# A change to a kernel

A Trainium2 kernel in Tile. Each change is traced through the code before it is run; then its result is given, and at the end why.

## The reference

~~~python
import jax, jax.numpy as jnp
from jax import lax
import numpy as np
D_MODEL = 2048
BATCH = 1
SEQ = 512
DEPTH = 1
CHUNK = 64
D_MIX = D_MODEL
D_A = D_MIX // 2
D_B = D_MIX - D_A
GROUP_DIM = 64
N_GROUPS_A = D_A // GROUP_DIM
N_GROUPS_B = D_B // GROUP_DIM
CONV_A_WIDTH = 3
CONV_B_WIDTH = 31
D_IN = 3 * D_A + 2 * D_B
D_FF = 4 * D_MODEL
EPS = 1e-6
kernel_name = "hybrid_shortconv_conformer_conv_block"
def rms_norm(x, gain):
    xf = x.astype(jnp.float32)
    y = xf * lax.rsqrt(jnp.mean(xf * xf, axis=-1, keepdims=True) + EPS)
    return (y * gain.astype(jnp.float32)).astype(x.dtype)
def layer_norm(x, gain, bias):
    xf = x.astype(jnp.float32)
    mu = jnp.mean(xf, axis=-1, keepdims=True)
    var = jnp.mean(jnp.square(xf - mu), axis=-1, keepdims=True)
    y = (xf - mu) * lax.rsqrt(var + EPS)
    return (y * gain.astype(jnp.float32) + bias.astype(jnp.float32)).astype(x.dtype)
def causal_dwconv(u, w):
    k, c = w.shape
    return lax.conv_general_dilated(
        u, w[:, None, :].astype(u.dtype),
        window_strides=(1,),
        padding=[(k - 1, 0)],
        dimension_numbers=("NWC", "WIO", "NWC"),
        feature_group_count=c,
    )
def setup_inputs(seed: int = 0) -> dict:
    key = jax.random.key(seed)
    ks = jax.random.split(key, 16)
    f32 = jnp.float32
    def normal(k, shape, scale):
        return jax.random.normal(k, shape, f32) * scale
    def gain(k, n):
        return jnp.ones((DEPTH, n), f32) + normal(k, (DEPTH, n), 0.02)
    return {
        "x": normal(ks[0], (BATCH, SEQ, D_MODEL), 1.0),
        "mix_pre_gain": gain(ks[1], D_MODEL),
        "w_in": normal(ks[2], (DEPTH, D_MODEL, D_IN), D_MODEL ** -0.5),
        "conv_a_w": normal(ks[3], (DEPTH, CONV_A_WIDTH, D_A), CONV_A_WIDTH ** -0.5),
        "conv_b_w": normal(ks[4], (DEPTH, CONV_B_WIDTH, D_B), CONV_B_WIDTH ** -0.5),
        "conv_b_bias": normal(ks[5], (DEPTH, D_B), 0.02),
        "ln_b_gain": gain(ks[6], D_B),
        "ln_b_bias": normal(ks[7], (DEPTH, D_B), 0.02),
        "w_out": normal(ks[8], (DEPTH, D_MIX, D_MODEL), D_MIX ** -0.5),
        "mix_post_gain": gain(ks[9], D_MODEL),
        "mlp_pre_gain": gain(ks[10], D_MODEL),
        "w_up": normal(ks[11], (DEPTH, D_MODEL, D_FF), D_MODEL ** -0.5),
        "w_down": normal(ks[12], (DEPTH, D_FF, D_MODEL), D_FF ** -0.5),
        "mlp_post_gain": gain(ks[13], D_MODEL),
    }
def reference(x, mix_pre_gain, w_in, conv_a_w, conv_b_w, conv_b_bias, ln_b_gain,
              ln_b_bias, w_out, mix_post_gain, mlp_pre_gain, w_up, w_down,
              mlp_post_gain):
    h = x
    for l in range(DEPTH):
        u = rms_norm(h, mix_pre_gain[l])
        p = jnp.einsum("bsd,de->bse", u, w_in[l])
        b_gate, c_gate, v_a, val_b, gate_b = jnp.split(
            p, [D_A, 2 * D_A, 3 * D_A, 3 * D_A + D_B], axis=-1)
        y_a = b_gate * causal_dwconv(c_gate * v_a, conv_a_w[l])
        g = val_b * jax.nn.sigmoid(gate_b)
        g = causal_dwconv(g, conv_b_w[l]) + conv_b_bias[l].astype(g.dtype)
        y_b = jax.nn.silu(layer_norm(g, ln_b_gain[l], ln_b_bias[l]))
        mixed = jnp.concatenate([y_a, y_b], axis=-1)
        o = jnp.einsum("bse,ed->bsd", mixed, w_out[l])
        h = h + rms_norm(o, mix_post_gain[l])
        m = rms_norm(h, mlp_pre_gain[l])
        z = jnp.square(jax.nn.relu(jnp.einsum("bsd,df->bsf", m, w_up[l])))
        z = jnp.einsum("bsf,fd->bsd", z, w_down[l])
        h = h + rms_norm(z, mlp_post_gain[l])
    return h
_drawn_inputs = setup_inputs
def setup_inputs(seed=0):
    import zlib
    import numpy as np
    out = dict(_drawn_inputs(seed))
    spreads = {}
    factors = {'conv_b_bias': 3.24,
     'ln_b_gain': 5.826,
     'ln_b_bias': 7.285,
     'mix_post_gain': 3.732,
     'mlp_pre_gain': 13.362,
     'mlp_post_gain': 17.156}
    for name, (base, spread) in spreads.items():
        noise = np.random.default_rng([zlib.crc32(name.encode()), seed]).standard_normal(out[name].shape)
        drawn = base * np.exp(spread * noise) if base else spread * noise
        out[name] = __import__('jax').numpy.asarray(drawn.astype(out[name].dtype))
    for name, factor in factors.items():
        out[name] = (out[name] * factor).astype(out[name].dtype)
    return out
~~~

## The kernel

This version passes the check below.

~~~python
from collections import deque
from contextlib import ExitStack
import concourse.bass as bass
import concourse.tile as tile
from concourse import mybir
from concourse._compat import with_exitstack
F32 = mybir.dt.float32
F32R = mybir.dt.float32r
AF = mybir.ActivationFunctionType
ALU = mybir.AluOpType
P = 128
S = 512
TOK = S // 2
D = 2048
DA = 1024
FF = 8192
EPS = 1e-6
KT = D // P
HALF = KT // 2
WCOLS = HALF * P
TAPS_A = 3
TAPS_B = 31
NB = DA // P
N_UP = FF // P
CHUNK = HALF
N_CHUNK = N_UP // CHUNK
START = 4
UP_PLAIN = 8
MT_B, MT_C, MT_V, MT_VAL, MT_GATE = (i * NB for i in range(5))
_PAR = {}
_at = 0
for _name, _n in (
    ("mix_pre_gain", KT),
    ("conv_a_w", TAPS_A * NB),
    ("conv_b_w", TAPS_B * NB),
    ("conv_b_bias", NB),
    ("ln_b_gain", NB),
    ("ln_b_bias", NB),
    ("mix_post_gain", KT),
    ("mlp_pre_gain", KT),
    ("mlp_post_gain", KT),
):
    _PAR[_name] = _at
    _at += _n
N_PAR = _at
@with_exitstack
def encoder_block(ctx: ExitStack, tc: tile.TileContext, x, par, w_in, w_out, w_up, w_down, out):
    nc = tc.nc
    pool = lambda name, bufs, **kw: ctx.enter_context(tc.tile_pool(name=name, bufs=bufs, **kw))
    const = pool("const", 1)
    stats = pool("stats", 2)
    tmp = pool("tmp", 9)
    raws = pool("raws", 6)
    slots = pool("slots", 42)
    psum = pool("psum", 7, space=bass.MemoryType.PSUM)
    psum_stat = pool("psum_stat", 1, space=bass.MemoryType.PSUM)
    dram = pool("dram", 1, space=bass.MemoryType.DRAM)
    ctx.enter_context(tc.manual_schedule())
    serial = iter(range(1 << 20))
    new = lambda p, shape, dt, tag: p.tile(shape, dt, name=f"{tag}_{next(serial)}", tag=tag)
    scratch = lambda cols=S: new(tmp, [P, cols], F32, "tmp")
    slot = lambda shape, dt=F32: new(slots, shape, dt, "slot")
    bank = lambda cols=S: new(psum, [P, cols], F32, "bank")
    par_sb = const.tile([P, N_PAR], F32, name="par_sb")
    nc.scalar.dma_start(par_sb[:, :KT], par[:, :KT])
    col = lambda name, i: par_sb[:, _PAR[name] + i : _PAR[name] + i + 1]
    ones = const.tile([P, P], F32, name="ones")
    nc.gpsimd.memset(ones, 1.0)
    eps = const.tile([P, 1], F32, name="eps")
    nc.gpsimd.memset(eps, EPS)
    def split(value, hi, lo, gain=None):
        if gain is None:
            nc.scalar.activation(hi, value, AF.Copy)
            nc.vector.tensor_tensor(lo, value, hi.bitcast(F32), op=ALU.subtract)
        else:
            nc.scalar.activation(hi, value, AF.Copy, scale=gain)
            nc.vector.scalar_tensor_tensor(
                out=lo, in0=value, scalar=gain, in1=hi.bitcast(F32), op0=ALU.mult, op1=ALU.subtract
            )
    def split_pair(value, gain=None):
        t = slot([P, 2, S], F32R)
        split(value, t[:, 0, :], t[:, 1, :], gain)
        return t
    class Stationary:
        def __init__(self):
            self.ahead = 1
            self.sources, self.raw, self.jobs, self.high, self.parts = [], [], [], [], []
            self.taken = 0
        def source(self, ap):
            self.sources.append(ap)
            return len(self.sources) - 1
        def load(self, upto):
            while len(self.raw) < min(upto, len(self.sources)):
                t = new(raws, [P, WCOLS], F32, "raw")
                nc.sync.dma_start(t, self.sources[len(self.raw)])
                self.raw.append(t)
        def get(self, n):
            self.load(n + 1)
            return self.raw[n]
        def pieces(self, count):
            assert not self.raw and not self.parts
            for n in range(count):
                self.raw.append(new(raws, [P, WCOLS], F32, "raw"))
                self.high.append(None)
                self.parts.append((slot([P, WCOLS], F32R), slot([P, WCOLS], F32R)))
            raw, parts = list(self.raw), list(self.parts)
            def load(i):
                c = slice(i * 2 * P, (i + 1) * 2 * P)
                for n in range(count):
                    nc.sync.dma_start(raw[n][:, c], self.sources[n][:, c])
            def cut(i):
                c = slice(i * 2 * P, (i + 1) * 2 * P)
                for n in range(count):
                    split(raw[n][:, c], *(t[:, c] for t in parts[n]))
            return load, cut
        def plain(self, ap):
            n = self.source(ap)
            self.jobs.append((lambda: self.get(n), n + 1))
        def strassen(self, l11, l12, l21, l22):
            n11, n21, n22, n12 = (self.source(a) for a in (l11, l21, l22, l12))
            s = {}
            def add(name, a, b, op=ALU.subtract):
                s[name] = slot([P, WCOLS])
                nc.vector.tensor_tensor(s[name], a, b, op=op)
            def p1():
                return self.get(n11)
            def p6():
                add("s1", self.get(n21), self.get(n22), ALU.add)
                add("s2", s["s1"], self.get(n11))
                return s["s2"]
            def p5():
                return s["s1"]
            def p2():
                return self.get(n12)
            def p7():
                add("s3", self.get(n11), self.get(n21))
                return s["s3"]
            def p4():
                add("s4", self.get(n12), s["s2"])
                return self.get(n22)
            def p3():
                return s["s4"]
            first = n11
            self.jobs += [
                (p1, 0), (p6, 0), (p5, 0), (p2, 0), (p7, first + 2), (p4, first + 4), (p3, first + 4)
            ]
        def prepare(self, upto):
            upto = min(upto, len(self.jobs))
            while len(self.parts) < upto:
                while len(self.high) < min(len(self.parts) + 2, len(self.jobs)):
                    value = self.jobs[len(self.high)][0]()
                    hi = slot([P, WCOLS], F32R)
                    nc.scalar.activation(hi, value, AF.Copy)
                    self.high.append((value, hi))
                value, hi = self.high[len(self.parts)]
                lo = slot([P, WCOLS], F32R)
                nc.vector.tensor_tensor(lo, value, hi.bitcast(F32), op=ALU.subtract)
                done = self.jobs[len(self.parts)][1]
                if done:
                    self.load(done + self.ahead)
                self.parts.append((hi, lo))
        def take(self, n, ahead):
            first = self.taken
            self.taken += n
            self.prepare(self.taken + ahead)
            got = self.parts[first : first + n]
            self.parts[first : first + n] = [None] * n
            return got
    W = Stationary()
    halves = lambda w: [w[:, h * WCOLS : (h + 1) * WCOLS] for h in range(2)]
    def plain_tiles(w, order, group=0):
        for h in range(2):
            for m in order[:group]:
                W.plain(halves(w[m])[h])
        for m in order[group:]:
            for h in halves(w[m]):
                W.plain(h)
    in_plan = [("b", j, m + j) for j in range(NB) for m in (MT_GATE, MT_VAL)]
    in_plan += [("a", j, m + j) for j in range(NB) for m in (MT_C, MT_V, MT_B)]
    plain_tiles(w_in, [m for _, _, m in in_plan], START)
    plain_tiles(w_out, list(range(KT)), START)
    plain_tiles(w_up, list(range(UP_PLAIN)), START)
    for m in range(UP_PLAIN, N_UP, 2):
        W.strassen(*halves(w_up[m]), *halves(w_up[m + 1]))
    for c in range(N_CHUNK - 1):
        for m in range(KT):
            W.plain(w_down[c, m])
    for _ in range(2):
        for m in range(KT):
            W.plain(w_down[N_CHUNK - 1, m])
    def products(ps, blocks, first=True, last=True):
        todo = []
        for (shi, slo), (mhi, mlo) in blocks:
            todo += [(shi, mlo), (slo, mhi)]
        todo += [(shi, mhi) for (shi, _), (mhi, _) in blocks]
        for n, (s, m) in enumerate(todo):
            nc.tensor.matmul(ps, s, m, start=first and n == 0, stop=last and n == len(todo) - 1)
    def block(part, b):
        return tuple(w[:, b * P : (b + 1) * P] for w in part)
    def both(pair, cols=slice(0, S)):
        return pair[:, 0, cols], pair[:, 1, cols]
    def full_tile(parts, moving):
        ps = bank()
        products(ps, [(block(parts[k // HALF], k % HALF), both(moving[k])) for k in range(KT)])
        return ps
    def k_major(n, make_moving):
        pss = [bank() for _ in range(n)]
        for k in range(KT):
            h, b = divmod(k, HALF)
            if b == 0:
                parts = W.take(n, 0)
            if HALF // 2 <= b and b - HALF // 2 < n:
                W.prepare(W.taken + b - HALF // 2 + 1)
            mhi, mlo = both(make_moving(k))
            for ps, part in zip(pss, parts):
                hi, lo = block(part, b)
                nc.tensor.matmul(ps, hi, mlo, start=k == 0, stop=False)
                nc.tensor.matmul(ps, lo, mhi, start=False, stop=False)
                nc.tensor.matmul(ps, hi, mhi, start=False, stop=k == KT - 1)
        return pss
    def column_sums(tiles, cols=S):
        ps = new(psum_stat, [P, S], F32, "sums")
        for n, t in enumerate(tiles):
            nc.tensor.matmul(ps[:, :cols], ones, t, start=n == 0, stop=n == len(tiles) - 1)
        return ps[:, :cols]
    def inverse_root(ps, count, cols=S):
        y, v = scratch(cols), scratch(cols)
        nc.scalar.activation(y, ps, AF.Abs_reciprocal_sqrt, scale=1.0 / count, bias=eps)
        nc.vector.tensor_scalar(
            out=v, in0=ps, scalar1=1.0 / count, scalar2=EPS, op0=ALU.mult, op1=ALU.add
        )
        nc.vector.scalar_tensor_tensor(out=v, in0=v, scalar=-0.5, in1=y, op0=ALU.mult, op1=ALU.mult)
        nc.vector.tensor_tensor(v, v, y, op=ALU.mult)
        r = new(stats, [P, cols], F32, "rstd")
        nc.vector.scalar_tensor_tensor(out=r, in0=v, scalar=1.5, in1=y, op0=ALU.add, op1=ALU.mult)
        return r
    class Sum:
        def __init__(self, cols=S):
            self.total, self.cols = None, cols
        def add(self, t):
            if self.total is None:
                self.total = new(stats, [P, self.cols], F32, "sum")
                nc.gpsimd.tensor_copy(self.total, t)
            else:
                nc.gpsimd.tensor_tensor(self.total, self.total, t, op=ALU.add)
        def square(self, t):
            sq = scratch(self.cols)
            nc.scalar.activation(sq, t, AF.Square)
            return sq
        def add_square(self, t):
            self.add(self.square(t))
    chains = [deque() for _ in range(3)]
    norm_steps = deque()
    def pump(n):
        while n > 0:
            ready = [c for c in chains if c]
            for c in ready:
                c.popleft()()
            n -= len(ready)
            if not any(chains[:2]) and norm_steps and norm_steps[0][0]:
                cost, f = norm_steps.popleft()
                f()
                n -= cost
            elif not ready:
                return
    def pump_sums():
        if not any(chains[:2]) and norm_steps and not norm_steps[0][0]:
            norm_steps.popleft()[1]()
    xs = {}
    def load_x(upto):
        for k in range(len(xs), min(upto, KT)):
            xs[k] = scratch()
            nc.sync.dma_start(xs[k], x[:, k * S : (k + 1) * S])
    x_sum = Sum()
    load_pieces, cut_pieces = W.pieces(START)
    def mixer_input(k):
        if k % 2 == 0 and k < HALF:
            cut_pieces(k // 2)
        load_x(k + 6)
        t = split_pair(xs[k], col("mix_pre_gain", k))
        x_sum.add_square(xs[k])
        u.append(t)
        return t
    for i in range(HALF // 2):
        load_x(min(2 * i + 1, 5))
        load_pieces(i)
        load_x(min(2 * i + 2, 5))
    nc.scalar.dma_start(par_sb[:, KT:], par[:, KT:])
    W.load(START + 2)
    u = []
    pss = k_major(START, mixer_input)
    W.ahead = 6
    x_sums = column_sums([x_sum.total])
    half_par = const.tile([P, (TAPS_B + 2) * NB], F32, name="half_par")
    half = {}
    for name, at, n in (
        ("conv_b_w", 0, TAPS_B * NB), ("ln_b_gain", TAPS_B * NB, NB), ("ln_b_bias", (TAPS_B + 1) * NB, NB)
    ):
        nc.vector.tensor_scalar(
            out=half_par[:, at : at + n], in0=par_sb[:, _PAR[name] : _PAR[name] + n],
            scalar1=0.5, scalar2=None, op0=ALU.mult,
        )
        half[name] = at
    half_col = lambda name, i: half_par[:, half[name] + i : half[name] + i + 1]
    conv_b, conv_sum = [], Sum()
    norm = {}
    def glu(j, ps_gate, ps_val):
        g = slot([P, TAPS_B - 1 + S])
        nc.gpsimd.memset(g[:, : TAPS_B - 1], 0.0)
        t, v = scratch(), scratch()
        nc.vector.tensor_tensor(t, ps_gate, norm["x"], op=ALU.mult)
        nc.scalar.activation(t, t, AF.Tanh, scale=0.5)
        nc.vector.tensor_tensor(v, ps_val, norm["x"], op=ALU.mult)
        nc.vector.scalar_tensor_tensor(
            out=g[:, TAPS_B - 1 :], in0=t, scalar=1.0, in1=v, op0=ALU.add, op1=ALU.mult
        )
        if j % 2 == 0:
            norm["conv"] = slot([P, 2, S])
        acc = norm["conv"][:, j % 2, :]
        conv_b.append(acc)
        def tap(k):
            w = half_col("conv_b_w", k * NB + j)
            if k == 0:
                nc.vector.tensor_scalar(
                    out=acc, in0=g[:, :S], scalar1=w, scalar2=col("conv_b_bias", j),
                    op0=ALU.mult, op1=ALU.add,
                )
            else:
                nc.vector.scalar_tensor_tensor(
                    out=acc, in0=g[:, k : k + S], scalar=w, in1=acc, op0=ALU.mult, op1=ALU.add
                )
        chains[j % 2].extend((lambda k=k: tap(k)) for k in range(TAPS_B))
        chains[j % 2].append(lambda: conv_sum.add(acc))
    mixed = [None] * KT
    def short_conv(j, ps_c, ps_v, ps_b):
        r = norm["x"]
        c, v, b, t = (scratch() for _ in range(4))
        cv = slot([P, TAPS_A - 1 + S])
        nc.gpsimd.memset(cv[:, : TAPS_A - 1], 0.0)
        for to, ps in ((c, ps_c), (v, ps_v), (b, ps_b)):
            nc.vector.tensor_tensor(to, ps, r, op=ALU.mult)
        def tap(k):
            w = col("conv_a_w", k * NB + j)
            if k == 0:
                nc.vector.tensor_scalar(
                    out=t, in0=cv[:, :S], scalar1=w, scalar2=None, op0=ALU.mult
                )
            else:
                nc.vector.scalar_tensor_tensor(
                    out=t, in0=cv[:, k : k + S], scalar=w, in1=t, op0=ALU.mult, op1=ALU.add
                )
        def finish():
            mixed[j] = split_pair(b)
        chains[2].append(lambda: nc.vector.tensor_tensor(cv[:, TAPS_A - 1 :], c, v, op=ALU.mult))
        chains[2].extend((lambda k=k: tap(k)) for k in range(TAPS_A))
        chains[2].append(lambda: nc.vector.tensor_tensor(b, b, t, op=ALU.mult))
        chains[2].append(finish)
    ln_sum = Sum()
    def ln_mean():
        norm["mean"] = column_sums([conv_sum.total])
    def ln_center(j):
        t = conv_b[j]
        nc.vector.scalar_tensor_tensor(
            out=t, in0=norm["mean"], scalar=-1.0 / DA, in1=t, op0=ALU.mult, op1=ALU.add
        )
        ln_sum.add_square(t)
    def ln_var():
        norm["var"] = column_sums([ln_sum.total])
    def ln_root():
        norm["ln"] = inverse_root(norm["var"], DA)
    scaled = {}
    def ln_scale(j, stage):
        t = conv_b[j]
        if stage == 0:
            nc.vector.tensor_tensor(t, t, norm["ln"], op=ALU.mult)
            nc.scalar.activation(
                t, t, AF.Identity, scale=half_col("ln_b_gain", j), bias=half_col("ln_b_bias", j)
            )
            scaled[j] = scratch()
            nc.scalar.activation(scaled[j], t, AF.Tanh)
        elif stage == 1:
            nc.vector.scalar_tensor_tensor(
                out=t, in0=scaled[j], scalar=1.0, in1=t, op0=ALU.add, op1=ALU.mult
            )
        else:
            mixed[NB + j] = split_pair(t)
    def layer_norm():
        norm_steps.append((0, ln_mean))
        norm_steps.extend((1, lambda j=j: ln_center(j)) for j in range(NB))
        norm_steps.append((0, ln_var))
        norm_steps.append((5, ln_root))
        for i in range(NB + 2):
            for stage in range(3):
                if 0 <= i - stage < NB:
                    norm_steps.append((1, lambda j=i - stage, stage=stage: ln_scale(j, stage)))
    def x_norm():
        norm["x"] = inverse_root(x_sums, D)
    held = {"a": [], "b": []}
    evacuate = [x_norm] + [
        lambda j=j: glu(j, pss[2 * j], pss[2 * j + 1]) for j in range(START // 2)
    ]
    for kind, j, m in in_plan[START:]:
        parts = W.take(2, 2)
        for f in evacuate:
            f()
        evacuate = []
        pump_sums()
        ps = full_tile(parts, u)
        held[kind].append(ps)
        if len(held[kind]) == (2 if kind == "b" else 3):
            evacuate.append(
                lambda f=glu if kind == "b" else short_conv, j=j, a=held[kind]: f(j, *a)
            )
            held[kind] = []
            if kind == "b" and j == NB - 1:
                evacuate.append(layer_norm)
        pump(10)
    last_short = evacuate
    o, o_sum = [None] * KT, Sum()
    def keep_output(m, ps):
        if m % 2 == 0:
            norm["o"] = slot([P, 2, S])
        o[m] = norm["o"][:, m % 2, :]
        nc.scalar.activation(o[m], ps, AF.Copy)
        sq = o_sum.square(ps)
        if m < KT - 1:
            o_sum.add(sq)
        return sq
    def mixed_input(k):
        if k == 0:
            for f in last_short:
                f()
        while mixed[k] is None:
            pump(1)
        return mixed[k]
    pss = k_major(START, mixed_input)
    evacuate = [lambda m=m, ps=ps: keep_output(m, ps) for m, ps in enumerate(pss)]
    for m in range(START, KT):
        parts = W.take(2, 2)
        for f in evacuate:
            f()
        ps = full_tile(parts, mixed)
        evacuate = [lambda m=m, ps=ps: keep_output(m, ps)]
    last_sq = evacuate[0]()
    xr = []
    for k in range(0, KT, 2):
        t = slot([P, 2, S])
        nc.sync.dma_start(t, x[:, k * S : (k + 2) * S].rearrange("p (a b) -> p a b", a=2))
        xr.append(t)
    rstd_o = inverse_root(column_sums([o_sum.total, last_sq]), D)
    h_dram = dram.tile([P, KT * S], F32, name="h_dram")
    h_sum = Sum()
    lower, upper = slice(0, TOK), slice(TOK, S)
    mlp_in = []
    def mlp_input(k):
        h, t = xr[k // 2][:, k % 2, :], o[k]
        nc.vector.tensor_tensor(t, t, rstd_o, op=ALU.mult)
        nc.vector.scalar_tensor_tensor(
            out=h, in0=t, scalar=col("mix_post_gain", k), in1=h, op0=ALU.mult, op1=ALU.add
        )
        nc.scalar.activation(o[k], h, AF.Copy, scale=col("mlp_pre_gain", k))
        mlp_in.append(split_pair(o[k]))
        nc.scalar.dma_start(h_dram[:, k * S : (k + 1) * S], h)
        h_sum.add_square(h)
        return mlp_in[k]
    z_dram = dram.tile([P, N_UP * S], F32, name="z_dram")
    def relu_squared(m, value, out):
        nc.scalar.activation(out, value, AF.Relu)
        nc.scalar.activation(out, out, AF.Square)
        nc.scalar.dma_start(z_dram[:, m * S : (m + 1) * S], out)
    def h_norm():
        r = inverse_root(column_sums([h_sum.total]), D)
        nc.vector.tensor_tensor(r, r, r, op=ALU.mult)
        norm["h squared"] = r
    add = lambda out, a, b, op=ALU.add: nc.vector.tensor_tensor(out, a, b, op=op)
    t12, t3, t4 = [], [], []
    def right_sums(i):
        even, odd = o[2 * i], o[2 * i + 1]
        if i % 2 == 0:
            t3.append(slot([P, 4, TOK], F32R))
        if i % 4 == 0:
            t4.append(slot([P, 4, TOK]))
        s12, s3 = scratch(), scratch(TOK)
        add(s12[:, lower], even[:, upper], even[:, lower], ALU.subtract)
        add(s12[:, upper], odd[:, upper], s12[:, lower], ALU.subtract)
        add(s3, odd[:, upper], even[:, upper], ALU.subtract)
        add(t4[i // 4][:, i % 4, :], s12[:, upper], odd[:, lower], ALU.subtract)
        t12.append(split_pair(s12))
        split(s3, t3[i // 2][:, i % 2 * 2, :], t3[i // 2][:, i % 2 * 2 + 1, :])
    def last_right_sum(i):
        split(t4[i // 4][:, i % 4, :], *both(mlp_in[2 * i], upper))
    right_factor = {
        "r11": lambda i: both(mlp_in[2 * i], lower),
        "r21": lambda i: both(mlp_in[2 * i + 1], lower),
        "r22": lambda i: both(mlp_in[2 * i + 1], upper),
        "t1": lambda i: both(t12[i], lower),
        "t2": lambda i: both(t12[i], upper),
        "t3": lambda i: (t3[i // 2][:, i % 2 * 2, :], t3[i // 2][:, i % 2 * 2 + 1, :]),
        "t4": lambda i: both(mlp_in[2 * i], upper),
    }
    pending = deque()
    def run_pending():
        while pending:
            pending.popleft()()
    pss = k_major(START, mlp_input)
    late = [h_norm] + [lambda m=m, ps=ps: relu_squared(m, ps, scratch()) for m, ps in enumerate(pss)]
    for m in range(START, UP_PLAIN):
        parts = W.take(2, 2)
        run_pending()
        ps = full_tile(parts, mlp_in)
        pending.extend(late)
        late = []
        pending.append(lambda m=m, ps=ps: relu_squared(m, ps, scratch()))
        n = HALF // (UP_PLAIN - START)
        for i in range((m - START) * n, (m - START + 1) * n):
            right_sums(i)
    late_sums = deque(range(HALF))
    def product(name):
        (part,) = W.take(1, 3)
        run_pending()
        for _ in range(2):
            if late_sums:
                last_right_sum(late_sums.popleft())
        ps = bank(TOK)
        products(ps, [(block(part, i), right_factor[name](i)) for i in range(HALF)])
        return ps
    def evacuate(f, *args):
        pending.append(lambda: f(*args))
    for m in range(UP_PLAIN, N_UP, 2):
        c1, c2 = scratch(), scratch()
        p1, u = scratch(TOK), scratch(TOK)
        evacuate(nc.scalar.activation, p1, product("r11"), AF.Copy)
        evacuate(add, u, p1, product("t2"))
        p5 = product("t1")
        evacuate(add, c1[:, upper], u, p5)
        evacuate(add, c1[:, lower], p1, product("r21"))
        evacuate(add, u, u, product("t3"))
        evacuate(add, c2[:, upper], u, p5)
        evacuate(add, c2[:, lower], u, product("t4"), ALU.subtract)
        evacuate(relu_squared, m + 1, c2, c2)
        evacuate(add, c1[:, upper], c1[:, upper], product("r22"))
        evacuate(relu_squared, m, c1, c1)
    acc = []
    z, z_raw = {}, {}
    def load_z(k):
        z_raw[k] = scratch()
        nc.sync.dma_start(z_raw[k], z_dram[:, k * S : (k + 1) * S])
    def scale_z(k):
        add(z_raw[k], z_raw[k], norm["h squared"], ALU.mult)
    def split_z(k):
        z[k] = split_pair(z_raw.pop(k))
    def accumulate(c, m, ps, cols):
        if c == 0:
            if m % 2 == 0:
                norm["acc"] = slot([P, 2, S])
            acc.append(norm["acc"][:, m % 2, :])
            nc.scalar.activation(acc[m], ps, AF.Copy)
        else:
            add(acc[m][:, cols], acc[m][:, cols], ps)
    def down_tile(c, m, cols=slice(0, S)):
        (part,) = W.take(1, 3)
        run_pending()
        ps = bank(cols.stop - cols.start)
        products(ps, [(block(part, i), both(z[c * CHUNK + i], cols)) for i in range(CHUNK)])
        pending.append(lambda: accumulate(c, m, ps, cols))
    for k in range(2):
        load_z(k)
    for k in range(CHUNK):
        if k + 2 < CHUNK:
            load_z(k + 2)
        scale_z(k)
        split_z(k)
    for c in range(N_CHUNK - 1):
        for m in range(KT):
            down_tile(c, m)
            k = (c + 1) * CHUNK + m // 2
            if m % 2 == 0:
                load_z(k)
                if m > 0:
                    split_z(k - 1)
            else:
                scale_z(k)
        split_z((c + 2) * CHUNK - 1)
    h_back = {}
    def finish(cols, z_sum, last_sq):
        r = inverse_root(column_sums([z_sum.total, last_sq], TOK), D, TOK)
        for m in range(KT):
            def one(m=m):
                t, h = acc[m][:, cols], h_back[m]
                add(t, t, r, ALU.mult)
                nc.vector.scalar_tensor_tensor(
                    out=h[:, cols], in0=t, scalar=col("mlp_post_gain", m), in1=h[:, cols],
                    op0=ALU.mult, op1=ALU.add,
                )
                nc.sync.dma_start(out[:, m * S + cols.start : m * S + cols.stop], h[:, cols])
            yield one
    todo = deque()
    for n, cols in enumerate((lower, upper)):
        z_sum = Sum(TOK)
        for m in range(KT):
            down_tile(N_CHUNK - 1, m, cols)
            if n == 0:
                if m % 2 == 0:
                    pair = slot([P, 2, S])
                    nc.sync.dma_start(
                        pair, h_dram[:, m * S : (m + 2) * S].rearrange("p (a b) -> p a b", a=2)
                    )
                h_back[m] = pair[:, m % 2, :]
            if m < KT - 1:
                pending.append(lambda m=m, s=z_sum, cols=cols: s.add_square(acc[m][:, cols]))
            if todo and m > 0:
                pending.append(todo.popleft())
        run_pending()
        sq = z_sum.square(acc[KT - 1][:, cols])
        steps = finish(cols, z_sum, sq)
        todo.extend(steps)
        if n == 1:
            while todo:
                todo.popleft()()
def _blocks(w, k_order):
    k, m = w.shape
    w = w.reshape(k // P, P, m // P, P)[k_order]
    return w.transpose(2, 1, 0, 3).reshape(m // P, P, len(k_order) * P)
def _channels(v):
    return v.reshape(-1, P).T
def kernel(**inputs):
    import numpy as np
    import concourse.bacc as bacc
    from concourse.bass_utils import run_bass_kernel_spmd
    a = {k: np.asarray(v) for k, v in inputs.items()}
    natural = list(range(KT))
    even_odd = natural[0::2] + natural[1::2]
    w_up, w_down = a["w_up"][0], a["w_down"][0]
    arrays = {
        "x_in": a["x"][0].T.reshape(KT, P, S).transpose(1, 0, 2).reshape(P, KT * S),
        "par_in": np.concatenate([_channels(a[name][0]) for name in _PAR], axis=1),
        "w_in_in": _blocks(a["w_in"][0], natural),
        "w_out_in": _blocks(a["w_out"][0], natural),
        "w_up_in": np.concatenate(
            [
                _blocks(w_up[:, : UP_PLAIN * P], natural),
                _blocks(w_up[:, UP_PLAIN * P :], even_odd),
            ]
        ),
        "w_down_in": np.stack(
            [
                _blocks(w_down, list(range(c * CHUNK, (c + 1) * CHUNK)))
                for c in range(N_CHUNK)
            ]
        ),
    }
    arrays = {k: np.ascontiguousarray(v) for k, v in arrays.items()}
    nc = bacc.Bacc("TRN2", target_bir_lowering=False, num_devices=1, dynamic_dma_scratch_size=1024)
    args = [nc.dram_tensor(k, v.shape, F32, kind="ExternalInput").ap() for k, v in arrays.items()]
    args.append(nc.dram_tensor("h_out", (P, KT * S), F32, kind="ExternalOutput").ap())
    with tile.TileContext(nc) as tc:
        encoder_block(tc, *args)
    r = run_bass_kernel_spmd(nc, [arrays], core_ids=[0])
    got = r.results[0]["h_out"]
    return got.reshape(P, KT, S).transpose(2, 1, 0).reshape(1, S, D)
~~~

## The check

Each version is built for the chip and then run in the instruction-level simulator with its race detector on. The run must end, and the outputs must be finite and agree with the reference within bounds. A version can fail by a data race, a semaphore race, a deadlock, NaN or inf, wrong values, a read of memory that it has not written, or a refusal by the build. The simulator fills memory that was never written with NaN and refuses most reads of bytes that still belong to an earlier tile. Tile gives a tile its slot at its first write; tiles of one tag take their slots in the order in which the code first writes them, while other ready work may be reordered; a deadlock over slots is found when the kernel is built. The race detector takes semaphore waits and drains, with what follows from them, as order. Queue order serves between TensorE's matmuls and transposes, except in the row-tile case below; on another engine it does not order a compute instruction's write after an earlier compute instruction's read, whatever the distance. It also counts as data races, when nothing orders them, two engines on one PSUM bank and 32-partition quadrant, reads included; two matmuls from different row tiles of one tiling mode into one bank and quadrant; and two Pool instructions in which different Q7 cores both read or both write the same 16 partitions, the cores being counted from each operand's start partition. A wait on an engine's compute instruction covers its earlier compute instructions. Most reads of SBUF or PSUM bytes last written under another tensor's name are refused, padding included.

## Change 1, to the kernel above

~~~diff
--- before.py
+++ after.py
@@ -188,13 +188,15 @@
     for _ in range(2):
         for m in range(KT):
             W.plain(w_down[N_CHUNK - 1, m])
-    def products(ps, blocks, first=True, last=True):
+    def products(ps, blocks, at=None, f=None):
         todo = []
         for (shi, slo), (mhi, mlo) in blocks:
             todo += [(shi, mlo), (slo, mhi)]
         todo += [(shi, mhi) for (shi, _), (mhi, _) in blocks]
         for n, (s, m) in enumerate(todo):
-            nc.tensor.matmul(ps, s, m, start=first and n == 0, stop=last and n == len(todo) - 1)
+            if n == at:
+                f()
+            nc.tensor.matmul(ps, s, m, start=n == 0, stop=n == len(todo) - 1)
     def block(part, b):
         return tuple(w[:, b * P : (b + 1) * P] for w in part)
     def both(pair, cols=slice(0, S)):
@@ -203,20 +205,22 @@
         ps = bank()
         products(ps, [(block(parts[k // HALF], k % HALF), both(moving[k])) for k in range(KT)])
         return ps
-    def k_major(n, make_moving):
+    def together(pss, parts, b, moving, first, last, cols=slice(0, S)):
+        mhi, mlo = both(moving, cols)
+        for ps, part in zip(pss, parts):
+            hi, lo = block(part, b)
+            nc.tensor.matmul(ps[:, cols], hi, mlo, start=first, stop=False)
+            nc.tensor.matmul(ps[:, cols], lo, mhi, start=False, stop=False)
+            nc.tensor.matmul(ps[:, cols], hi, mhi, start=False, stop=last)
+    def k_major(n, make_moving, blocks=KT):
         pss = [bank() for _ in range(n)]
-        for k in range(KT):
-            h, b = divmod(k, HALF)
+        for k in range(blocks):
+            b = k % HALF
             if b == 0:
                 parts = W.take(n, 0)
             if HALF // 2 <= b and b - HALF // 2 < n:
                 W.prepare(W.taken + b - HALF // 2 + 1)
-            mhi, mlo = both(make_moving(k))
-            for ps, part in zip(pss, parts):
-                hi, lo = block(part, b)
-                nc.tensor.matmul(ps, hi, mlo, start=k == 0, stop=False)
-                nc.tensor.matmul(ps, lo, mhi, start=False, stop=False)
-                nc.tensor.matmul(ps, hi, mhi, start=False, stop=k == KT - 1)
+            together(pss, parts, b, make_moving(k), k == 0, k == blocks - 1)
         return pss
     def column_sums(tiles, cols=S):
         ps = new(psum_stat, [P, S], F32, "sums")
@@ -243,8 +247,8 @@
                 nc.gpsimd.tensor_copy(self.total, t)
             else:
                 nc.gpsimd.tensor_tensor(self.total, self.total, t, op=ALU.add)
-        def square(self, t):
-            sq = scratch(self.cols)
+        def square(self, t, cols=None):
+            sq = scratch(cols or self.cols)
             nc.scalar.activation(sq, t, AF.Square)
             return sq
         def add_square(self, t):
@@ -433,36 +437,102 @@
         while mixed[k] is None:
             pump(1)
         return mixed[k]
+    lower, upper = slice(0, TOK), slice(TOK, S)
     pss = k_major(START, mixed_input)
     evacuate = [lambda m=m, ps=ps: keep_output(m, ps) for m, ps in enumerate(pss)]
-    for m in range(START, KT):
+    for m in range(START, KT - 2):
         parts = W.take(2, 2)
         for f in evacuate:
             f()
         ps = full_tile(parts, mixed)
         evacuate = [lambda m=m, ps=ps: keep_output(m, ps)]
-    last_sq = evacuate[0]()
-    xr = []
-    for k in range(0, KT, 2):
-        t = slot([P, 2, S])
-        nc.sync.dma_start(t, x[:, k * S : (k + 2) * S].rearrange("p (a b) -> p a b", a=2))
-        xr.append(t)
-    rstd_o = inverse_root(column_sums([o_sum.total, last_sq]), D)
     h_dram = dram.tile([P, KT * S], F32, name="h_dram")
     h_sum = Sum()
-    lower, upper = slice(0, TOK), slice(TOK, S)
-    mlp_in = []
-    def mlp_input(k):
-        h, t = xr[k // 2][:, k % 2, :], o[k]
-        nc.vector.tensor_tensor(t, t, rstd_o, op=ALU.mult)
+    xr, rstd_o, mlp_in = [], {}, {}
+    def load_xr(k):
+        while len(xr) <= min(k // 2, HALF - 1):
+            t, n = slot([P, 2, S]), 2 * len(xr)
+            nc.sync.dma_start(t, x[:, n * S : (n + 2) * S].rearrange("p (a b) -> p a b", a=2))
+            xr.append(t)
+    def half_tile(m, cols, **hook):
+        ps = bank(TOK)
+        n = (m - (KT - 2)) * 2
+        products(
+            ps,
+            [(block(parts[n + k // HALF], k % HALF), both(mixed[k], cols)) for k in range(KT)],
+            **hook,
+        )
+        return ps
+    def half_sums(pss, cols):
+        squares = [o_sum.square(ps, TOK) for ps in pss]
+        rstd_o[cols.start] = column_sums([o_sum.total[:, cols]] + squares, TOK)
+    def half_norm(pss, cols):
+        for m, ps in zip((KT - 2, KT - 1), pss):
+            nc.scalar.activation(o[m][:, cols], ps, AF.Copy)
+        rstd_o[cols.start] = inverse_root(rstd_o[cols.start], D, TOK)
+    def residual(k, cols):
+        h, t = xr[k // 2][:, k % 2, cols], o[k][:, cols]
+        if cols.stop - cols.start == S:
+            for c in (lower, upper):
+                nc.vector.tensor_tensor(t[:, c], t[:, c], rstd_o[c.start], op=ALU.mult)
+        else:
+            nc.vector.tensor_tensor(t, t, rstd_o[cols.start], op=ALU.mult)
         nc.vector.scalar_tensor_tensor(
             out=h, in0=t, scalar=col("mix_post_gain", k), in1=h, op0=ALU.mult, op1=ALU.add
         )
+    def mlp_split(k, cols):
+        if k not in mlp_in:
+            mlp_in[k] = slot([P, 2, S], F32R)
+        h = xr[k // 2][:, k % 2, :]
+        split(h[:, cols], *both(mlp_in[k], cols), col("mlp_pre_gain", k))
+    def keep_h(k):
+        h = xr[k // 2][:, k % 2, :]
+        nc.scalar.dma_start(h_dram[:, k * S : (k + 1) * S], h)
         nc.scalar.activation(o[k], h, AF.Copy, scale=col("mlp_pre_gain", k))
-        mlp_in.append(split_pair(o[k]))
-        nc.scalar.dma_start(h_dram[:, k * S : (k + 1) * S], h)
         h_sum.add_square(h)
-        return mlp_in[k]
+    norm["o"] = slot([P, 2, S])
+    o[KT - 2], o[KT - 1] = (norm["o"][:, n, :] for n in range(2))
+    parts = W.take(4, 0)
+    for f in evacuate:
+        f()
+    load_xr(3)
+    first = [half_tile(m, lower) for m in (KT - 2, KT - 1)]
+    second = [half_tile(KT - 2, upper, at=16, f=lambda: half_sums(first, lower))]
+    half_norm(first, lower)
+    W.prepare(W.taken + START)
+    second.append(half_tile(KT - 1, upper))
+    HEAD = 4
+    parts = W.take(START, 0)
+    pss = [bank() for _ in range(START)]
+    residual(0, lower)
+    for k in range(HEAD):
+        if k + 1 < HEAD:
+            residual(k + 1, lower)
+        mlp_split(k, lower)
+        together(pss, parts, k, mlp_in[k], k == 0, False, lower)
+        if k == 0:
+            half_sums(second, upper)
+    half_norm(second, upper)
+    residual(0, upper)
+    for k in range(HEAD):
+        residual(k + 1, upper if k + 1 < HEAD else slice(0, S))
+        mlp_split(k, upper)
+        together(pss, parts, k, mlp_in[k], False, False, upper)
+        load_xr(k + 5)
+    for k in range(HEAD):
+        keep_h(k)
+    for k in range(HEAD, KT):
+        b = k % HALF
+        if b == 0:
+            parts = W.take(START, 0)
+        if HALF // 2 <= b and b - HALF // 2 < START:
+            W.prepare(W.taken + b - HALF // 2 + 1)
+        load_xr(k + 5)
+        if k + 1 < KT:
+            residual(k + 1, slice(0, S))
+        mlp_split(k, slice(0, S))
+        together(pss, parts, b, mlp_in[k], False, k == KT - 1)
+        keep_h(k)
     z_dram = dram.tile([P, N_UP * S], F32, name="z_dram")
     def relu_squared(m, value, out):
         nc.scalar.activation(out, value, AF.Relu)
@@ -502,7 +572,6 @@
     def run_pending():
         while pending:
             pending.popleft()()
-    pss = k_major(START, mlp_input)
     late = [h_norm] + [lambda m=m, ps=ps: relu_squared(m, ps, scratch()) for m, ps in enumerate(pss)]
     for m in range(START, UP_PLAIN):
         parts = W.take(2, 2)
@@ -563,24 +632,31 @@
         ps = bank(cols.stop - cols.start)
         products(ps, [(block(part, i), both(z[c * CHUNK + i], cols)) for i in range(CHUNK)])
         pending.append(lambda: accumulate(c, m, ps, cols))
-    for k in range(2):
-        load_z(k)
-    for k in range(CHUNK):
-        if k + 2 < CHUNK:
-            load_z(k + 2)
-        scale_z(k)
-        split_z(k)
+    z_steps = deque()
+    def prepare_z(c):
+        for i in range(CHUNK + 4):
+            for f, behind in ((load_z, 0), (scale_z, 2), (split_z, 4)):
+                if 0 <= i - behind < CHUNK:
+                    z_steps.append(lambda f=f, k=c * CHUNK + i - behind: f(k))
+    def z_step(n):
+        while n > 0 and z_steps:
+            z_steps.popleft()()
+            n -= 1
+    def first_z(k):
+        while k not in z:
+            z_step(1)
+        z_step(3)
+        return z[k]
+    prepare_z(0)
+    pending.append(lambda: z_step(8))
+    run_pending()
+    for m, ps in enumerate(k_major(START, first_z, CHUNK)):
+        pending.append(lambda m=m, ps=ps: accumulate(0, m, ps, slice(0, S)))
     for c in range(N_CHUNK - 1):
-        for m in range(KT):
+        prepare_z(c + 1)
+        for m in range(START if c == 0 else 0, KT):
             down_tile(c, m)
-            k = (c + 1) * CHUNK + m // 2
-            if m % 2 == 0:
-                load_z(k)
-                if m > 0:
-                    split_z(k - 1)
-            else:
-                scale_z(k)
-        split_z((c + 2) * CHUNK - 1)
+            z_step(-(-len(z_steps) // (KT - m)))
     h_back = {}
     def finish(cols, z_sum, last_sq):
         r = inverse_root(column_sums([z_sum.total, last_sq], TOK), D, TOK)
~~~

### Trace

1. Hunks in order.
 - `products`: `first/last` go; a hook `at, f` comes.
 - `k_major`: inner loop moves to `together`, which takes `cols`; `blocks` is new.
 - `Sum.square`: optional width.
 - Output and MLP entry: w_out tiles 14 and 15 become four half-width tiles (`bank(TOK)`); `rstd_o` becomes two TOK tiles; `xr` loads are staggered; `mlp_in` becomes a dict; k 0..3 run lower then upper columns, k 4..15 full. Tags touched: bank (7), sums (1), slot (42), tmp (9), rstd and sum (2 each).
 - Down entry: w_down tiles 0..3 of chunk 0 go through `k_major(START, first_z, CHUNK)`; z work is a step queue.

2. `products`: no caller passes `first` or `last`, so start is n==0 and stop is the last n, as before. In `k_major`, b = k % 8 matches the former divmod. With blocks=8 the stop falls at k=7.

3. Weight order. w_out jobs after the group of four tiles are m.h0, m.h1. The loop to m=13 leaves 14.h0, 14.h1, 15.h0, 15.h1, and `W.take(4, 0)` takes those. `n = (m - 14) * 2` and `parts[n + k // HALF]` select 0,1 for m=14 and 2,3 for m=15. w_up's first four are h0 of tiles 0..3, taken before HEAD; k=8 takes h1. For w_down chunk 0, `take(4, 0)` gives m=0..3, and the loop resumes at `START if c == 0`. `parts` is rebound only after the last `half_tile`.

4. Can the upper columns of `pss` accumulate onto stale data? The first write of each bank is `together(..., k == 0, False, lower)` with start=True; the upper writes all have start=False. The Trainium skill (PSUM) says first_mm clears the bits of the whole 2 KiB bank in the quadrants written, here all four since M=128, and that a matmul without it overwrites where the bit is clear. Lower matmuls set only columns 0..255. The first upper matmul at k=0 (hi·mlo) therefore overwrites 256..511, and later ones add. No other start touches that bank: `half_sums(second)` at k==0 writes the psum_stat bank. The sum over k is complete: lower 0..3, upper 0..3, full 4..15, stop at 15.

5. Banks. first uses 2, second 2, pss 4: eight in all against 7. `half_norm(first, lower)`, the last reader of first, is issued before `second[1]`, so at pss time second (2) plus pss (4) make 6. second is freed by `half_norm(second, upper)`. Sums slot: the first tile is read by `inverse_root` in `half_norm(first)` before `half_sums(second)` writes the next. Closed.

6. Does the hook make a cycle? At n=16 of second[0], ACT squares first[0] and first[1], whose matmuls precede on TensorE; TensorE then waits for ACT and for Pool's `o_sum.add` of m=13, run from `evacuate` before. Nothing there waits on second[0]. o_sum holds m=0..13, and the two squares add 14 and 15. `total[:, cols]` is [P,256], like the squares.

7. Slots at `W.prepare(W.taken + START)`: a first count is mixed 16, o 8, xr 2, weights 4+4 parts (16) plus one high = 43, one over 42. However, tile 14's two parts have their last use in second[0], already issued, so four slots are free: 39. It fits.
 Earlier, at `take(4, 0)`: 16 + 7 + 9 = 32. `load_xr(3)` makes 34.

8. Slots in the k loop. k=3 has mixed gone. At k=7: mlp_in 8, o 8, xr[3..6] 4, weights 17, total 37. k=13: 14 + 8 + 2 + 13 = 37. k=15: the prepare gives 17 weights; mlp_in 16, o 8, xr[7] 1, total exactly 42. `keep_h(13)`, the last reader of xr[6], is issued before, so the 42nd slot exists. The former version met the same 42.

9. xr before read: `load_xr(3)` loads pairs 0,1. HEAD upper k=0 loads pair 2, k=1 pair 3, k=3 first does residual(4) on pair 2. k=4: load_xr(9) gives pair 4; residual(5) reads pair 2. k=14: residual(15) reads pair 7, loaded at k=9 (min(7,7)). Each read follows its load.

10. Residual coverage. Lower: 0, then 1,2,3. Upper: 0, then 1,2,3; then 4 in full, with both halves of `t` multiplied by `rstd_o[0]` and `rstd_o[256]`. Main: 5..15. Each k is scaled once per column. o[14] and o[15] get lower columns from first and upper columns from second before use. The `mlp_in` slot's upper half is written by `mlp_split(k, upper)` before the matmul reading it. `keep_h(k)` comes after both halves of h, and overwrites o[k] with gain·h, as `right_sums` needs. The split now computes hi = round(h·gain) and lo = h·gain − hi, the same value.

11. Stats tags. rstd: lower and upper are the two live tiles; norm["x"] and norm["ln"] ended in mixing. `h_norm` asks for a third after residual(15), so one is free. sum: o_sum and h_sum, two. The tmp peak here is a few tiles.

12. z queue. The first 8 steps: load0, load1, load2, scale0, load3, scale1, load4, scale2. That is five tmp tiles, after the last relu_squared of c1 in `pending`; nine suffice. k=0: split0 completes z[0], then load5, scale3, split1: 12 done. k=1..4 take three each, reaching 24 at k=4, with z[k] present each time (split1 at step 12; split2 at 15; split3 at 18). So all eight are split by k=4.
 Later chunks: c=0 has 12 tiles for 24 steps, two each. Other c: ceil(24/16)=2 and so on, and at m=15 the divisor is 1, so the queue empties before the next chunk reads it.

13. Slots in the down phase: weights 17 and z 8 during k_major; later z 16, acc 8, weights 9 = 33. The first `split_z` follows every product reading mlp_in, t12, t3, t4. Four k_major banks are freed by `accumulate(0, m, ...)` in the next `run_pending`, in order m=0..3, so `acc.append` order and the even-m slot hold. "h squared" lives until the last `scale_z`, before `finish`.

14. Hazards. ACT copies and DVE products on o and the PSUM reads by ACT and DVE of the sums are tracked accesses of named tiles, whose waits Tile emits. Operands stay legal: fp32 PSUM reads on ACT/DVE, none on Pool; `o_sum.add` reads SBUF scratch. DRAM reads of z_dram rows 0..7 follow their writes.

15. Weighing: the narrowest place is k=15 with 42 of 42 slots, closed by `keep_h(13)`. The riskiest new access is the start=False write to upper columns, closed by the start=True matmul at k=0 clearing the whole bank's bits. No fault was found; the forecast is that the version passes.

Verdict before the run: it passes the check (chance of passing: 87 in 100).

### Result

The version gave wrong values.

~~~text
output 0 (1, 512, 2048): relative error 1.431e+00 (under 2e-2 is asked for); farthest at (0, 480, 2030): -269.9339904785156 for -0.4216127395629883
~~~

## Trying a fix

The message reports relative error 1.431, farthest at (0, 480, 2030); channel 2030 is in tile 15. After the loop to m=13, `evacuate` still holds `keep_output(13, ps)`. The change runs `norm["o"] = slot([P, 2, S])` and binds `o[KT - 2], o[KT - 1]` before `for f in evacuate`. Since 13 is odd, `keep_output` then sets `o[13]` to half 1 of that new pair, which is also `o[15]`, instead of half 1 of tile 12's pair. `half_norm` overwrites tile 13 there with tile 15. `residual(13, ...)` scales those bytes and `keep_h(13)` replaces them with gain times h, before `residual(15, ...)` reads them. Tiles 13 and 15 of h are wrong. The repair must let tile 13 take the old pair first; moving the two binding lines below the evacuation does so without another slot.

~~~diff
--- before.py
+++ after.py
@@ -491,9 +491,9 @@
         nc.scalar.activation(o[k], h, AF.Copy, scale=col("mlp_pre_gain", k))
         h_sum.add_square(h)
-    norm["o"] = slot([P, 2, S])
-    o[KT - 2], o[KT - 1] = (norm["o"][:, n, :] for n in range(2))
     parts = W.take(4, 0)
     for f in evacuate:
         f()
+    norm["o"] = slot([P, 2, S])
+    o[KT - 2], o[KT - 1] = (norm["o"][:, n, :] for n in range(2))
     load_xr(3)
     first = [half_tile(m, lower) for m in (KT - 2, KT - 1)]
~~~

`keep_output(13)` now writes beside tile 12, and the new pair holds only tiles 14 and 15, each filled in both column halves by `half_norm`. The number of slots stays the same; the new pair is first written later, after the first `xr` loads, so pressure does not rise. The remaining risk is a second numerical slip hidden by the large error, most likely in the split-column entry or the z queue, whose order was recounted and holds. Chance of passing: 93 in 100.

The patched version passed the check.

The run confirms that the two moved lines cure the wrong values, and no second fault showed behind them. It was a run in the simulator, and the patched version was not run on a chip. The patch adds no wait of its own and keeps the half-width tiles, the split-column entry and the z queue. It gives up no part of the change. The code shows no other place to mend.

## Why change 1 failed

The deciding rule is the code's: a deferred `keep_output` reads `norm["o"]` when it is called, and allocates only when `m % 2 == 0`. Before the change, `keep_output(14)` made the new pair itself, after the call for m=13 had run.

One effect comes later still: `keep_h(15)` overwrites what `right_sums(6)` reads as `o[13]`. The accesses are properly ordered, but those meant for tile 13's half go to tile 15's, so a chip would compute the same wrong dataflow; not run.

The trace in hindsight. Step 10 is where it went wrong. Its sentence that `o[14]` and `o[15]` get their columns from first and second is true of those writes, but the step assumed that each index had its own half. "Each k is scaled once per column" fails for the shared half, which is scaled for 13 and again for 15. Its claim that `keep_h(k)` leaves in `o[k]` what `right_sums` needs fails for 13. Step 6 placed the m=13 call "from `evacuate` before" the hook, but followed only its square into `o_sum`. That part holds, since the square reads `ps`.

The slot counts of steps 7 and 8 counted eight `o` pairs without asking which half each index got. Step 7's 34 after `load_xr(3)` is one short for the change as written, since `keep_output(13)` had already written the eighth pair: it is 35, and 34 in the patched version. Step 9 has a harmless slip: pair 4 is loaded by `load_xr(8)` at k=3 of the upper loop, so `load_xr(9)` at k=4 loads nothing. The printed order showed it: `norm["o"] = slot([P, 2, S])`, then `W.take(4, 0)`, then the deferred call, whose odd branch reads `norm["o"]`. Step 1 did not list this rebinding, and no step quoted it. Step 15's "No fault was found" falls with step 10. Its two closures, of the slots at k=15 and of the start=False writes, hold in the patched version.

To carry over. When a change assigns a shared name such as `norm["o"]` directly, list the deferred calls still queued at that line and work out which tile each will read when it runs. Check the odd member of a pair in particular, since it relies on the allocation made by the even one.
